# A change to a kernel

A Trainium2 kernel in raw Bass. Each change is traced through the code before it is run; then its result is given, and at the end why.

## The inputs

From the reference program:

~~~python
D_MODEL = 1024
BATCH = 1
SEQ = 256
DEPTH = 4
N_MIXERS = 3
N_LAYERS_A = (DEPTH + 2) // 3
N_LAYERS_B = (DEPTH + 1) // 3
N_LAYERS_C = DEPTH // 3
HEAD_DIM = 64
ROT_DIM = HEAD_DIM // 4
ROPE_THETA = 500000.0
NORM_EPS = 1e-6
NEG_INF = -1e30
Q_BLOCK = 128
DIFF_HEADS = D_MODEL // (2 * HEAD_DIM)
DIFF_QK_WIDTH = DIFF_HEADS * 2 * HEAD_DIM
DIFF_V_DIM = 2 * HEAD_DIM
DIFF_SUBLN_EPS = 1e-5
MOBA_HEADS = D_MODEL // HEAD_DIM
MOBA_BLOCK = 256
MOBA_TOPK = 3
NSA_HEADS = D_MODEL // HEAD_DIM
NSA_GROUPS = NSA_HEADS // 4
NSA_REP = NSA_HEADS // NSA_GROUPS
NSA_Q_BLOCK = 64
CMP_LEN = 32
CMP_STRIDE = 16
CMP_HIDDEN = 4 * HEAD_DIM
SLC_BLOCK = 64
SLC_TOPK = 16
WINDOW = 512
FORCED_SCORE = 1e9
NSA_KV_WIDTH = NSA_GROUPS * HEAD_DIM
NSA_IN_WIDTH = NSA_HEADS * HEAD_DIM + 6 * NSA_KV_WIDTH + 3 * NSA_HEADS
D_FF = 2816
DEPTH_2 = 2
RET_HEADS = D_MODEL // 128
RET_QK_DIM = 64
RET_V_DIM = 128
RET_QK = RET_HEADS * RET_QK_DIM
RET_V = RET_HEADS * RET_V_DIM
CHUNK = 128
N_MOD = 6
def setup_inputs(seed=0):
    out = dict(first_inputs(seed))
    for name, value in second_inputs(seed + 1).items():
        if name != "x":
            out[name + "_2"] = value
    return out
def setup_inputs(seed=0):
    import zlib
    import numpy as np
    out = dict(_drawn_inputs(seed))
    spreads = {}
    factors = {'b_ada_2': 8.0, 'norm1_2': 8.0, 'pool_scale_2': 8.0, 'norm2_2': 8.0, 'final_norm_2': 2.869}
    for name, (base, spread) in spreads.items():
        noise = np.random.default_rng([zlib.crc32(name.encode()), seed]).standard_normal(out[name].shape)
        drawn = base * np.exp(spread * noise) if base else spread * noise
        out[name] = jnp.asarray(drawn.astype(out[name].dtype))
    for name, factor in factors.items():
        out[name] = (out[name] * factor).astype(out[name].dtype)
    return out
~~~

## The kernel

This version passes the check below. Parts that the changes do not touch are left out, as marked.

~~~python
import math
from contextlib import ExitStack
import numpy as np
import concourse.bass as bass
from concourse import mybir
F32 = mybir.dt.float32
F32R = mybir.dt.float32r
BF16 = mybir.dt.bfloat16
ALU = mybir.AluOpType
ACT = mybir.ActivationFunctionType
AX = mybir.AxisListType
P = 128
D = 1024
S = 256
KC = D // P
FF = 2816
FC = FF // P
TW = 2048
NRAW = 4
HW = TW // 2
NSPLIT = 6
NEG = -1e30
SCALE = 0.125
class Queue:
    def __init__(self, sem):
        self.items, self.sem, self.n, self.met = [], sem, 0, {}
    def wait(self, *tokens):
        for t in tokens:
            if t is not None and isinstance(t[0], tuple):
                self.wait(*t)
            elif t is not None and self.met.get(t[0].name, 0) < t[1]:
                self.met[t[0].name] = t[1]
                self.items.append(lambda e, t=t: e.wait_ge(t[0], t[1]))
    def do(self, f):
        self.n += 1
        self.items.append(lambda e: f(e).then_inc(self.sem, 1))
        return (self.sem, self.n)
    def quiet(self, f):
        self.items.append(f)
    def dma(self, landed, out, src, **kw):
        landed.n += 16
        self.items.append(lambda e, s=landed.sem: e.dma_start(out, src, **kw).then_inc(s, 16))
        return (landed.sem, landed.n)
    def play(self, e):
        for f in self.items:
            f(e)
class Landing:
    def __init__(self, sem):
        self.sem, self.n = sem, 0
# ... lines 50 to 52 left out
    mask = np.concatenate([causal, np.zeros((P, P), np.float32), causal], 1)
# ... lines 54 to 61 left out
    def rope(theta, half):
        f = (np.float32(theta) ** (-np.arange(half, dtype=np.float32) / np.float32(half))).astype(np.float32)
        a = pos.astype(np.float32)[:, None] * f[None, :]
        return [np.asarray(g(a), np.float32).reshape(2, P, half).transpose(1, 0, 2).reshape(P, 2 * half)
                for g in (np.cos, np.sin)]
# ... lines 67 to 85 left out
SMALL = {}
# ... lines 87 to 91 left out
NSMALL = _at
def build(nc, a, out, mods, stop=None):
    ctx = ExitStack()
    with ctx:
        def sb(name, shape, dt=F32, where=ctx):
            return where.enter_context(nc.sbuf_tensor(name, shape, dt))
        def sem(name):
            return ctx.enter_context(nc.semaphore(name))
        RAW = [sb(f"RAW{i}", [P, TW]) for i in range(NRAW)]
        HI = [sb(f"HI{i}", [P, HW], F32R) for i in range(NSPLIT)]
        LO = [sb(f"LO{i}", [P, HW], F32R) for i in range(NSPLIT)]
        XH = sb("XH", [P, KC, S], F32R)
        XL = sb("XL", [P, KC, S], F32R)
        H = sb("H", [P, 2, D])
        G = [sb(f"G{i}", [P, D]) for i in range(4)]
        M = sb("M", [P, 2, D])
        JUNK = sb("JUNK", [P, D], BF16)
        CST = sb("CST", [P, NSMALL])
        ST = sb("ST", [P, 400])
        NH = sb("NH", [P, 16])
        ps = ctx.enter_context(nc.psum_tensor("ps", [P, 8, 512], F32))
        def cst(name):
            return CST[:, SMALL[name][0]:SMALL[name][1]]
        ident = cst("ident")
# ... lines 116 to 122 left out
        bank = [None] * 8
        stat_at = [0]
        m_free = [None, None]
        def stat(n=1):
            if stat_at[0] + n > 400:
                stat_at[0] = 0
            stat_at[0] += n
            return ST[:, stat_at[0] - n:stat_at[0]]
# ... lines 131 to 134 left out
        def load_more():
            while count["load"] < len(plan):
                i = count["load"]
                if i >= NRAW and (i - NRAW) not in released:
                    return
                sp.wait(raw_free[i % NRAW])
                for dst, src in plan[i][1]:
                    raw_token[i] = sp.dma(raw_landed[i % NRAW], dst(RAW[i % NRAW]), src)
                count["load"] += 1
        def release(i, token):
            raw_free[i % NRAW] = token
            released.add(i)
            load_more()
# ... lines 148 to 178 left out
        def take():
            n = count["taken"]
            load_more()
            prep_more()
            assert n in split_token, (n, count)
            count["taken"] += 1
            pe.wait(*split_token.pop(n))
            return n % NSPLIT
        def done(s, token):
            assert s == count["done"] % NSPLIT
            split_free[s] = token
            count["done"] += 1
        def take_raw():
            i = count["raw"]
            while plan[i][0] != "raw":
                i += 1
            count["raw"] = i + 1
            load_more()
            pe.wait(raw_token[i])
            return i
        def tile_ffn_in(w, jp, half):
            src = w[half * 512:(half + 1) * 512, :].rearrange("(c p) n -> p c n", p=P)
            views = []
            for gu in range(2):
                def dst(r, gu=gu):
                    return r[:, :].rearrange("p (c g n) -> p c g n", c=4, g=2)[:, :, gu, :]
                c0 = gu * FF + jp * 256
                views.append((dst, src[:, :, c0:c0 + 256]))
            return ("w", views, HW)
        def tile_rows(w, r0):
            return ("w", [(lambda r: r[:, :].rearrange("p (c n) -> p c n", c=2),
                           w[r0:r0 + 256, :].rearrange("(c p) n -> p c n", p=P))], HW)
        def tile_cols(w, c0, nw, half, kind="w", what=None):
            return (kind, [(lambda r: r[:, 0:4 * nw].rearrange("p (c n) -> p c n", c=4),
                            w[half * 512:(half + 1) * 512, c0:c0 + nw].rearrange("(c p) n -> p c n", p=P))],
                    2 * nw if what is None else what)
        def keep_clock(n, b):
            pe.wait(cst_token, bank[b])
            for _ in range(n):
                bank[b] = pe.do(lambda e: e.matmul(ps[:, b, 0:384], ident, cst("mask"), start=True, stop=True))
        g_free = [None] * 4
        g_at = [0]
        def gload(src, after=None, rows=1):
            i = g_at[0] % 4
            g_at[0] += 1
            assert g_free[i] != "open"
            pool.wait(g_free[i], after)
            src = src.partition_broadcast(P) if rows == 1 else src
            t = pool.dma(g_landed[i], G[i][:, :], src)
            g_free[i] = "open"
            return (i, t)
        def power(v, token, n=1):
            r = stat(n)
            pool.wait(token, nh_token)
            return r, pool.do(lambda e: e.tensor_tensor(r, v, NH[:, 0:n], ALU.pow))
        def rstd(ss, token, eps, n):
            v = stat(n)
            pool.wait(token)
            return power(v, pool.do(lambda e: e.tensor_scalar(v, ss, 1.0 / P, eps, ALU.mult, ALU.add)), n)
        junk = [None, None]
        sq_n = [0]
        def square(src, width, *tokens):
            ss = stat()
            u = sq_n[0] % 2
            sq_n[0] += 1
            act.wait(*tokens, junk[u])
            w = src.shape[1]
            sc = 1.0 if width is None else float(width) ** -0.5
            junk[u] = act.do(lambda e: e.activation(JUNK[:, u * 512:u * 512 + w], src, ACT.Square, scale=sc,
                                                    accum_out=ss))
            return ss, junk[u]
        def row_rstd(parts, eng):
            (s0, t0), (s1, t1) = parts
            v = stat()
            eng.wait(t0, t1)
            return power(v, eng.do(lambda e: e.tensor_scalar(v, s0, s1, 1e-6, ALU.add, ALU.add)))
        h_token = [[None, None], [None, None]]
        def part(x, h):
            return x[:, h * 512:(h + 1) * 512]
        def add_normed(t, g, coef, ready):
            stats, y = [None, None], [None, None]
            dve.wait(ready, g[1], m_free[t])
            def times(h):
                y[h] = dve.do(lambda e: e.scalar_tensor_tensor(
                    out=part(M[:, t, :], h), in0=ps[:, 4 + 2 * t + h, :], scalar=coef, in1=part(G[g[0]], h),
                    op0=ALU.mult, op1=ALU.mult))
            stats[0] = square(ps[:, 4 + 2 * t, :], D, ready)
            times(1)
            stats[1] = square(ps[:, 5 + 2 * t, :], D, y[1])
            dve.wait(stats[0][1])
            times(0)
            bank[4 + 2 * t], bank[5 + 2 * t] = y[0], stats[1][1]
            r, rt = row_rstd(stats, dve)
            def rest():
                dve.wait(rt, y[0])
                for h in range(2):
                    h_token[t][h] = dve.do(lambda e, h=h: e.scalar_tensor_tensor(
                        out=part(H[:, t, :], h), in0=part(M[:, t, :], h), scalar=r, in1=part(H[:, t, :], h),
                        op0=ALU.mult, op1=ALU.add))
                return y[0]
            return rest
        def add_gated(t, g, ready):
            dve.wait(ready, g[1], m_free[t])
            for h in range(2):
                y = dve.do(lambda e, h=h: e.tensor_tensor(part(M[:, t, :], h), ps[:, 4 + 2 * t + h, :],
                                                          part(G[g[0]], h), ALU.mult))
                bank[4 + 2 * t + h] = y
                dve.wait(y)
                h_token[t][h] = dve.do(lambda e, h=h: e.tensor_tensor(
                    part(H[:, t, :], h), part(H[:, t, :], h), part(M[:, t, :], h), ALU.add))
            return lambda: y
# ... lines 290 to 317 left out
        def flip_half(t, half, token):
            b = 2 * t + half
            pe.wait(token, cst_token, bank[b])
            for c in range(4):
                f = lambda e, c=c: e.transpose(ps[:, b, c * P:(c + 1) * P],
# ... lines 323 to 331 left out
        def rest_half(flipped):
            t, half, got, xh, hi = flipped
            dve.wait(hi, x_free[0])
            lo = dve.do(lambda e: e.tensor_tensor(XL[:, 4 * half:4 * half + 4, t * P:(t + 1) * P], got,
                                                  xh.bitcast(F32), ALU.subtract))
            bank[2 * t + half] = lo
            x_token[t][half] = (hi, lo)
        def joint(add, ready, gains, split_first=False, warm=True):
            add(0, ready[0])()
            m0 = normed(0, gains)()
# ... lines 342 to 357 left out
        def proj(w, blocks, evac):
            for n, (c0, nw) in enumerate(blocks):
# ... lines 360 to 393 left out
                evac(n, b, end)
        def rows_product(th, tl, chunks, groups, ready, hook=None):
            end = [None, None]
            for b in range(4, 8):
                pe.wait(bank[b])
            k0 = 0
            for n, size in enumerate(groups):
                slots = []
                for t in range(2):
                    for u in range(size):
# ... lines 404 to 406 left out
                        s = slots[u]
                        pe.wait(ready(k, t))
                        for x_, part_ in ((th(k, t), (HI, LO)), (tl(k, t), (HI,))):
                            for q in part_:
# ... lines 411 to 429 left out
        def ada_tile(i, k, half):
            A = ada_at["tensor"][:, k, :]
# ... lines 432 to 444 left out
        def ffn(w_in, w_out, phase, ada):
            AH = sb(f"AH{phase}", [P, FC, S], F32R, ph)
            AL = sb(f"AL{phase}", [P, FC, S], F32R, ph)
            SG = sb(f"SG{phase}", [P, 2, 2, S], F32, ph)
            AF = sb(f"AF{phase}", [P, 2, 2, S], F32, ph)
            ACC = sb(f"ACC{phase}", [P, 3, 512], F32, ph)
            ROW = sb(f"ROW{phase}", [1, 2, 512], F32, ph)
# ... lines 452 to 470 left out
            for jp in range(FC // 2):
# ... lines 472 to 494 left out
                i = jp % 2
                act.wait(tk, sg_free[i], phase_token)
                sg = act.do(lambda e, b=b, i=i: e.activation(SG[:, i], ps[:, b:b + 2, 0:S], ACT.Silu))
                dve.wait(sg, tk, af_free[i], phase_token)
                af = dve.do(lambda e, b=b, i=i: e.tensor_tensor(AF[:, i], SG[:, i], ps[:, b:b + 2, S:2 * S], ALU.mult))
                sg_free[i] = af
# ... lines 501 to 508 left out
            def hook(n):
                if n in (4, 8, 12) and n // 4 - 1 < len(ada):
                    ada_close(n // 4 - 1, n)
            return rows_product(lambda k, t: AH[:, k, t * P:(t + 1) * P],
                                lambda k, t: AL[:, k, t * P:(t + 1) * P], FC, [1] * 17 + [5], lambda k, t: tok[k // 2], hook)
        def plan_ffn(w_in, w_out, ada):
            for jp in range(FC // 2):
                plan.append(tile_ffn_in(w_in, jp, 0))
                plan.append(tile_ffn_in(w_in, jp, 1))
                if 1 <= jp <= 6 and (jp - 1) // 2 < len(ada):
                    q, half = (jp - 1) // 2, (jp - 1) % 2
                    l, blk = ada[q]
                    plan.append(tile_cols(a["w_ada_2"][l], blk * 512, 512, half, "ada", (q, half)))
            for n in range(FC // 2):
                plan.append(tile_rows(w_out, n * 256))
        def blocks_of(n):
            return [(c, min(512, n - c)) for c in range(0, n, 512)]
        def plan_proj(w, n):
            for c0, nw in blocks_of(n):
                plan.append(tile_cols(w, c0, nw, 0))
                plan.append(tile_cols(w, c0, nw, 1))
        def plan_rows(w):
            for r0 in range(0, w.shape[0], 256):
                plan.append(tile_rows(w, r0))
        rt_free = [None]
        def rope(src, dst, half, cos, sin, ready, dst_ready):
            nh = src.shape[2]
            n = 2 * nh * half
            R = [M[:, :, :].rearrange("p a b -> p (a b)")[:, j * n:(j + 1) * n]
# ... lines 538 to 540 left out
            x1, x2 = src[:, :, :, 0:half], src[:, :, :, half:2 * half]
            dve.wait(ready, rt_free[0], cst_token)
            for j, (x, f) in enumerate(((x1, cb), (x2, sb_), (x2, cb), (x1, sb_))):
                t = dve.do(lambda e, j=j, x=x, f=f: e.tensor_tensor(R[j], x, f, ALU.mult))
            dve.wait(t, dst_ready)
            dve.do(lambda e: e.tensor_tensor(dst[:, :, :, 0:half], R[0], R[1], ALU.subtract))
            t2 = dve.do(lambda e: e.tensor_tensor(dst[:, :, :, half:2 * half], R[2], R[3], ALU.add))
            rt_free[0] = t2
            return t, t2
        def turn_block(srcs, dst, ready, banks, after):
            n = len(srcs)
            pe.wait(ready, cst_token)
            for b in range(banks, banks + (n + 3) // 4):
                pe.wait(bank[b])
            for c, v in enumerate(srcs):
                f = lambda e, c=c, v=v: e.transpose(ps[:, banks + c // 4, (c % 4) * P:(c % 4 + 1) * P], v, ident)
                if c < n - 1:
                    pe.quiet(f)
            tk = pe.do(f)
            last = None
            act.wait(tk, after)
            for b in range((n + 3) // 4):
                m = min(4, n - 4 * b)
                got = ps[:, banks + b, 0:m * P].rearrange("p (c n) -> p c n", n=P)
                last = act.do(lambda e, b=b, m=m, got=got: e.activation(dst(4 * b, m), got, ACT.Copy))
                bank[banks + b] = last
            return last
        def attention(pairs, q_of, k_of, v_of, evac, ready, SB, PT, stats, kind="soft", DEC=None, lam=None,
                      tail=None):
            npair = len(pairs)
            s_tok, p_tok, pt_tok, tr_tok = {}, {}, {}, {}
            sb_free, pt_free = [None] * 3, [None, None]
            late = {}
            rec_tok = {}
            MX, NM, SM, RC, CF = stats
            def scores(i):
                b = 2 * (i % 2)
                pe.wait(ready, bank[b], bank[b + 1])
                for j in range(2):
                    h = pairs[i][j]
                    q, k = q_of(i, h), k_of(i, h)
                    if kind == "decay":
                        ops = ((0, 256, k(0, 128), q(0, 256)), (256, 128, k(128, 128), q(128, 128)))
                    else:
                        ops = ((0, 128, q(0, 128), k(0, 128)), (128, 256, q(128, 128), k(0, 256)))
                    for m, (c0, nw, x_, y_) in enumerate(ops):
                        f = lambda e, b=b, j=j, c0=c0, nw=nw, x_=x_, y_=y_, m=m: \
                            e.matmul(ps[:, b + j, c0:c0 + nw], x_, y_, start=True, stop=True)
                        if j == 1 and m == 1:
                            s_tok[i] = pe.do(f)
                        else:
                            pe.quiet(f)
            def soften(i):
                b, u = 2 * (i % 2), i % 3
                X = SB[:, u]
                if kind == "decay":
                    dve.wait(s_tok[i], sb_free[u], ready)
                    h0 = pairs[i][0]
                    p_tok[i] = dve.do(lambda e: e.tensor_tensor(X, ps[:, b:b + 2, 0:384], DEC[:, h0:h0 + 2, :], ALU.mult))
                    bank[b] = bank[b + 1] = p_tok[i]
                    return
                dve.wait(s_tok[i], sb_free[u], ready, cst_token)
                mk = cst("mask").unsqueeze(1).to_broadcast([P, 2, 384])
                t = dve.do(lambda e: e.tensor_tensor(X, ps[:, b:b + 2, 0:384], mk, ALU.add))
                bank[b] = bank[b + 1] = t
                dve.wait(t)
                dve.do(lambda e: e.tensor_reduce(MX[:, i, 0, :], X[:, :, 0:128], AX.X, ALU.max))
                t = dve.do(lambda e: e.tensor_reduce(MX[:, i, 1, :], X[:, :, 128:384], AX.X, ALU.max))
                dve.wait(t)
                t = dve.do(lambda e: e.tensor_scalar(NM[:, i], MX[:, i], -SCALE, None, ALU.mult))
                act.wait(t)
                for j in range(2):
                    for t_, (c0, c1) in enumerate(((0, 128), (128, 384))):
                        tk = act.do(lambda e, j=j, t_=t_, c0=c0, c1=c1: e.activation(
                            X[:, j, c0:c1], X[:, j, c0:c1], ACT.Exp, bias=NM[:, i, t_, j:j + 1],
                            scale=SCALE, accum_out=SM[:, i, t_, j:j + 1]))
                p_tok[i] = tk
            def recip(i):
                u = i % 3
                X = SB[:, u]
                if kind == "decay":
                    return
                dve.wait(p_tok[i])
                r = dve.do(lambda e: e.reciprocal(RC[:, i], SM[:, i]))
                rec_tok[i] = r
                if kind == "diff":
                    dve.wait(r, lam[1])
                    r = dve.do(lambda e: e.tensor_scalar(CF[:, i], RC[:, i, :, 1], lam[0], None, ALU.mult))
                    dve.wait(r)
                    for t_, (c0, c1) in enumerate(((0, 128), (128, 384))):
                        r = dve.do(lambda e, t_=t_, c0=c0, c1=c1: e.tensor_scalar(
                            X[:, 1, c0:c1], X[:, 1, c0:c1], CF[:, i, t_:t_ + 1], None, ALU.mult))
                    dve.wait(r)
                    for t_, (c0, c1) in enumerate(((0, 128), (128, 384))):
                        r = dve.do(lambda e, t_=t_, c0=c0, c1=c1: e.scalar_tensor_tensor(
                            out=X[:, 0, c0:c1], in0=X[:, 0, c0:c1], scalar=RC[:, i, t_, 0:1],
                            in1=X[:, 1, c0:c1], op0=ALU.mult, op1=ALU.add))
                    p_tok[i] = r
            def flip(i):
                u, v = i % 3, i % 2
                if kind == "decay":
                    pt_tok[i] = p_tok[i]
                    return
                nj = 1 if kind == "diff" else 2
                pe.wait(p_tok[i], bank[4], bank[5])
                for j in range(nj):
                    for c in range(3):
                        f = lambda e, j=j, c=c: e.transpose(ps[:, 4 + j, c * P:(c + 1) * P],
                                                            SB[:, u, j, c * P:(c + 1) * P], ident)
                        if j == nj - 1 and c == 2:
                            tk = pe.do(f)
                        else:
                            pe.quiet(f)
                sb_free[u] = tk
                act.wait(tk, pt_free[v])
                pt_tok[i] = act.do(lambda e: e.activation(PT[:, v, 0:nj, :], ps[:, 4:4 + nj, 0:384], ACT.Copy))
                bank[4] = bank[5] = pt_tok[i]
            def mix(i):
# ... lines 659 to 661 left out
                src = SB if kind == "decay" else PT
                nj = 1 if kind == "diff" else 2
                dv = P if kind in ("diff", "decay") else 64
                for j in range(nj):
                    for t in range(2):
                        o = ps[:, b, (t * nj + j) * dv:(t * nj + j + 1) * dv]
                        for m, kt in enumerate(range(t + 1)):
                            c0 = (0, 128, 256)[t + kt]
                            f = lambda e, o=o, j=j, c0=c0, kt=kt, t=t: e.matmul(
                                o, src[:, u, j, c0:c0 + P], v_of(i, pairs[i][j], kt),
                                start=(kt == 0), stop=(kt == t))
                            if j == nj - 1 and t == 1 and kt == 1:
                                tk = pe.do(f)
                            else:
                                pe.quiet(f)
                if kind == "decay":
                    sb_free[u] = tk
                else:
                    pt_free[u] = tk
                bank[b] = late[b] = evac(i, b, tk, rec_tok.get(i))
            def settle(b):
                if callable(late.get(b)):
                    bank[b] = late[b] = late[b]()
            for i in range(2):
                scores(i)
                soften(i)
            for i in range(npair):
                if i + 2 < npair:
                    scores(i + 2)
                recip(i)
                flip(i)
                if kind == "decay" and i >= 1:
                    mix(i - 1)
                if i + 2 < npair:
                    soften(i + 2)
                if i == npair - 1 and tail is not None:
                    tail()
                if kind != "decay" and i >= 1:
                    mix(i - 1)
            mix(npair - 1)
            settle(6 + npair % 2)
            settle(6 + (npair - 1) % 2)
            return bank[6 + (npair - 1) % 2]
        def turn_out(half, token):
            fl = [flip_half(t, half, token) for t in range(2)]
            for f in fl:
                rest_half(f)
        def out_product(chunks=8):
            e = rows_product(lambda k, t: XH[:, k, t * P:(t + 1) * P],
                             lambda k, t: XL[:, k, t * P:(t + 1) * P], chunks, [3, 5] if chunks == 8 else [4],
                             lambda k, t: x_token[t][k // 4])
            x_free[0] = e[1]
            return e
        def qkv_and_scores(w, n, TM, QT, KT, nrope, turns, more=None, st=None, turned=None):
            st = {} if st is None else st
            turned = [] if turned is None else turned
            def evac(i, b, tk):
                c0, nw = blocks_of(n)[i]
                act.wait(tk, phase_token)
                cp = act.do(lambda e: e.activation(TM[:, :, c0:c0 + nw], ps[:, b:b + 2, 0:nw], ACT.Copy))
                bank[b] = bank[b + 1] = cp
                st[i] = cp
                w_ = nrope(i)
                if w_:
                    v = TM[:, :, c0:c0 + w_].rearrange("p t (h d) -> p t h d", d=64)
                    r, r2 = rope(v, v, 8, cst("c8"), cst("s8"), cp, cp)
                    st[i] = r2
                if i >= 1:
                    turn_later(i - 1)
            def turn_later(i):
                if more is not None:
                    more(i)
                if i not in turns:
                    return
                srcs, dst = turns[i]
                for g in range(0, len(srcs), 8):
                    turned.append(turn_block(srcs[g:g + 8], lambda c, m, g=g: dst(c + g, m), st[i], 4, phase_token))
            proj(w, blocks_of(n), evac)
            turn_later(len(blocks_of(n)) - 1)
            return st, turned
        CS = sb("CS", [P, 8])
        ONE = sb("ONE", [P, 1])
        W2 = sb("W2", [P, 2, 2, 64])
        W2D = sb("W2D", [P, 2, 2, 64])
        PE2 = sb("PE2", [P, 2, 16])
        b_landed = [Landing(sem(f"s_b{i}")) for i in range(2)]
        pool.do(lambda e: e.memset(NH[:, :], -0.5))
        ones_token = nh_token = pool.do(lambda e: e.memset(ONE[:, :], 1.0))
        for t in range(2):
            hx = Landing(sem(f"s_h{t}"))
            h_token[t] = [sp.dma(hx, H[:, t, :], a["x"][0, t * P:(t + 1) * P, :])] * 2
        gains = (gload(a["norm_g"][0, 0, :]),)
        cst_token = act.dma(misc, CST[:, :], a["small"])
        cl = Landing(sem("s_c"))
        craw = pool.dma(cl, CS[:, :], a["c_2"][0, :].rearrange("(k p) -> p k", p=P), allow_slow_non_contiguous=True)
        act.wait(craw)
        c_token = act.do(lambda e: e.activation(CS[:, :], CS[:, :], ACT.Silu))
        for u in range(2):
            pool.dma(aux, W2D[:, :, u, :], a["nsa_cmp_w2"][0, 0].rearrange("(c p) d -> p c d", p=P))
        for kv in range(2):
            pool.dma(aux, W2[:, kv], a["nsa_cmp_w2"][0, kv].rearrange("(c p) d -> p c d", p=P))
            w2_token = pool.dma(aux, PE2[:, kv], a["nsa_cmp_pe"][0, kv].rearrange("(c l) d -> (l d) c", l=2), allow_slow_non_contiguous=True)
        fin, fout = a["ffn_w_in"], a["ffn_w_out"]
        mixers = [("diff", 0), ("moba", 0), ("nsa", 0), ("diff", 1)]
        steps = []
        blocks = [(l, b) for l in range(2) for b in range(12)]
# ... lines 768 to 774 left out
        for l in range(2):
            steps.append(("mix2", l))
            steps.append(("ffn2", l))
        if stop is not None:
            steps = steps[:stop]
        for s_ in steps:
# ... lines 781 to 794 left out
                    plan_rows(a[f"{kind}_w_out"][j])
            elif s_[0] == "mix2":
                l = s_[1]
                plan_proj(a["w_in_2"][l], 5632)
                plan_rows(a["w_pool_o_2"][l])
                plan_rows(a["w_ret_o_2"][l])
                plan_rows(a["w_out_2"][l])
            else:
                plan_ffn(a["w_ffn_in_2"][s_[1]], a["w_ffn_out_2"][s_[1]], [])
        load_more()
        phase_token = None
        ng = a["norm_g"]
        def mix_diff(i, j):
            TM = sb(f"TM{i}", [P, 2, 3072], F32, ph)
            QT = sb(f"QT{i}", [P, 8, S], F32, ph)
            KT = sb(f"KT{i}", [P, 8, S], F32, ph)
            SB = sb(f"SB{i}", [P, 3, 2, 384], F32, ph)
            PT = sb(f"PT{i}", [P, 2, 1, 384], F32, ph)
            stats = [sb(f"{n}{i}", [P, 8, 2, 2], F32, ph) for n in ("MX", "NM", "SM", "RC")]
            stats.append(sb(f"CF{i}", [P, 8, 2], F32, ph))
            LM = sb(f"LM{i}", [P, 4, 64], F32, ph)
            LS = sb(f"LS{i}", [P, 8], F32, ph)
            SG = sb(f"SGN{i}", [P, P], F32, ph)
            linit = 0.8 - 0.6 * math.exp(-0.3 * i)
            pool.wait(phase_token)
            pool.dma(misc2, SG[:, :], a["diff_subln"][j, :].partition_broadcast(P))
            lt = pool.dma(misc2, LM[:, :, :].rearrange("p a b -> p (a b)"),
                          a["diff_lambda"][j].rearrange("a b -> (a b)").partition_broadcast(P))
            def lam_ops():
                dve.wait(lt)
                t = dve.do(lambda e: e.tensor_tensor(LM[:, 0:4:2, :], LM[:, 0:4:2, :], LM[:, 1:4:2, :], ALU.mult))
                dve.wait(t)
                t = dve.do(lambda e: e.tensor_reduce(LS[:, 0:2], LM[:, 0:4:2, :], AX.X, ALU.add))
                act.wait(t)
                t = act.do(lambda e: e.activation(LS[:, 2:4], LS[:, 0:2], ACT.Exp))
                dve.wait(t)
                t = dve.do(lambda e: e.tensor_tensor(LS[:, 4:5], LS[:, 3:4], LS[:, 2:3], ALU.subtract))
                dve.wait(t)
                return dve.do(lambda e: e.tensor_scalar(LS[:, 5:6], LS[:, 4:5], -linit, None, ALU.add))
            def turns_for(n, dst, c0):
                srcs = [TM[:, t, c0 + c * P:c0 + (c + 1) * P] for t in range(2) for c in range(4)]
                def d(c, m):
                    t = c // 4
                    return dst[:, 4 * (n % 2):4 * (n % 2) + 4, t * P:(t + 1) * P]
                return srcs, d
            turns = {n: turns_for(n, QT if n < 2 else KT, n * 512) for n in range(4)}
            st, turned = qkv_and_scores(a["diff_w_in"][j], 3072, TM, QT, KT,
                                        lambda n: 512 if n < 4 else 0, turns)
            lt2 = lam_ops()
            pe.wait(st[4], st[5])
            def head(X):
                return lambda i, h: (lambda c0, n: X[(h % 2) * 64:(h % 2) * 64 + 64, h // 2, c0:c0 + n])
            def v_of(i, h, kt):
                return TM[:, kt, 2048 + (h // 2) * P:2048 + (h // 2 + 1) * P]
            ev = []
            dve.wait(lt)
            sg = dve.do(lambda e: e.tensor_scalar(SG[:, :], SG[:, :], 1.0 - linit, None, ALU.mult))
            def evac(n, b, tk, rec):
# ... lines 853 to 857 left out
                        JUNK[:, t * 512:t * 512 + P], ps[:, b, t * P:(t + 1) * P], ACT.Square,
                        accum_out=ss[:, t:t + 1]))
                r, rt = rstd(ss, junk[1], 1e-5, 2)
                def rest():
                    dve.wait(rt, sg, rt_free[0])
                    for t in range(2):
                        ev.append(dve.do(lambda e, t=t: e.scalar_tensor_tensor(
                            out=M[:, t, n * P:(n + 1) * P], in0=ps[:, b, t * P:(t + 1) * P], scalar=r[:, t:t + 1],
                            in1=SG[:, :], op0=ALU.mult, op1=ALU.mult)))
                    return ev[-1]
                return rest
            attention([(2 * n, 2 * n + 1) for n in range(8)], head(QT), head(KT), v_of, evac,
                      turned[-1], SB, PT, stats, "diff", lam=(LS[:, 5:6], lt2), tail=lambda: turn_out(0, ev[7]))
            turn_out(1, ev[-1])
            return out_product()
        def mix_moba(i, j):
            TM = sb(f"TM{i}", [P, 2, 3072], F32, ph)
            QT = sb(f"QT{i}", [P, 8, S], F32, ph)
            KT = sb(f"KT{i}", [P, 8, S], F32, ph)
            SB = sb(f"SB{i}", [P, 3, 2, 384], F32, ph)
            PT = sb(f"PT{i}", [P, 2, 2, 384], F32, ph)
            stats = [sb(f"{n}{i}", [P, 8, 2, 2], F32, ph) for n in ("MX", "NM", "SM", "RC")] + [None]
            def turns_for(n, dst, c0):
                srcs = [TM[:, t, c0 + c * P:c0 + (c + 1) * P] for t in range(2) for c in range(4)]
                def d(c, m):
                    t = c // 4
                    return dst[:, 4 * (n % 2):4 * (n % 2) + 4, t * P:(t + 1) * P]
                return srcs, d
            turns = {n: turns_for(n, QT if n < 2 else KT, n * 512) for n in range(4)}
            st, turned = qkv_and_scores(a["moba_w_in"][j], 3072, TM, QT, KT,
                                        lambda n: 512 if n < 4 else 0, turns)
            pe.wait(st[4], st[5])
            def head(X):
                return lambda i, h: (lambda c0, n: X[(h % 2) * 64:(h % 2) * 64 + 64, h // 2, c0:c0 + n])
            def v_of(i, h, kt):
                return TM[:, kt, 2048 + h * 64:2048 + (h + 1) * 64]
            RC = stats[3]
            ev = []
            def evac(n, b, tk, rec):
                dve.wait(tk, rt_free[0], rec)
                ev.append(dve.do(lambda e: e.tensor_tensor(
                    M[:, :, n * P:(n + 1) * P].rearrange("p t (h d) -> p t h d", d=64),
                    ps[:, b, 0:256].rearrange("p (t h d) -> p t h d", t=2, d=64),
                    RC[:, n].unsqueeze(3).to_broadcast([P, 2, 2, 64]), ALU.mult)))
                return ev[-1]
            attention([(2 * n, 2 * n + 1) for n in range(8)], head(QT), head(KT), v_of, evac,
                      turned[-1], SB, PT, stats, tail=lambda: turn_out(0, ev[3]))
            turn_out(1, ev[-1])
            return out_product()
        def mix_nsa(i, j):
            TM = sb(f"TM{i}", [P, 2, 2608], F32, ph)
            QT = sb(f"QT{i}", [P, 8, S], F32, ph)
            KSW = sb(f"KSW{i}", [P, 2, 4, S], F32, ph)
            KC = sb(f"KC{i}", [P, 4, 16], F32, ph)
            HK = sb(f"HK{i}", [P, 1, 2, 4, 32], F32, ph)
            HV = sb(f"HV{i}", [P, 2, 4, 4, 32], F32, ph)
            GS = sb(f"GS{i}", [P, 2, 16, 3], F32, ph)
            early = ExitStack()
            with early:
                XC = sb(f"XC{i}", [P, 2, 4, S], F32, early)
                E = sb(f"E{i}", [P, 2, 16, 4, 15], F32, early)
                DT = sb(f"DT{i}", [P, 2, 2, 512], F32, early)
                dve.wait(phase_token)
                z = dve.do(lambda e: e.memset(HV[:, :, :, :, :], 0.0))
                def q_turns(n):
                    srcs = [TM[:, t, n * 512 + c * P:n * 512 + (c + 1) * P] for t in range(2) for c in range(4)]
                    return srcs, lambda c, m: QT[:, 4 * n:4 * n + 4, (c // 4) * P:(c // 4 + 1) * P]
                def twice(c0, u):
                    return [DT[:, u, t, g * P:(g + 1) * P] for t in range(2) for g in range(4)]
                dt_free = [phase_token, phase_token]
                def double(c0, u, token):
                    pool.wait(token, dt_free[u])
                    for t in range(2):
                        tk = pool.do(lambda e, t=t: e.tensor_copy(
                            DT[:, u, t].rearrange("p (g u d) -> p g u d", g=4, u=2),
                            TM[:, t, c0:c0 + 256].rearrange("p (g d) -> p g d", g=4)
                            .unsqueeze(2).to_broadcast([P, 4, 2, 64])))
                    return tk
                def half_turn(c0, u, token, dst):
                    tk = double(c0, u, token)
                    turned.append(turn_block(twice(c0, u), lambda c, m: dst[:, :, (c // 4) * P:(c // 4 + 1) * P],
                                             tk, 4, phase_token))
                    dt_free[u] = turned[-1]
                def more(n):
                    if n == 2:
                        half_turn(1024, 0, st_[2], XC[:, 0])
                        half_turn(1280, 1, st_[2], XC[:, 1])
                    if n == 3:
                        half_turn(1536, 0, st_[3], KSW[:, 0])
                    if n == 4:
                        half_turn(2048, 1, st_[4], KSW[:, 1])
# ... lines 949 to 954 left out
                gs = act.do(lambda e: e.activation(GS[:, :, :, :].rearrange("p t h c -> p t (h c)"),
                                                   TM[:, :, 2560:2608], ACT.Sigmoid))
                dve.wait(turned[-1], phase_token, w2_token)
                for kv in range(2):
                    for odd in range(2):
# ... lines 960 to 1010 left out
            MC, SC, CC = (sb(f"{n}{i}", [P, 2, 16], F32, ph) for n in ("MC", "SC", "CC"))
            CG = sb(f"CG{i}", [P, 16, 2, 2], F32, ph)
            TP = sb(f"TP{i}", [P, 2, 2, 2, 64], F32, ph)
            cscope = ExitStack()
            with cscope:
                PC = sb(f"PC{i}", [P, 2, 16, 32], F32, cscope)
                PTC = sb(f"PTC{i}", [P, 8, P], F32, cscope)
                VB = sb(f"VB{i}", [P, 4, 4, 64], F32, cscope)
                dve.wait(kv_tok, cst_token)
                for g in range(4):
                    vb = dve.do(lambda e, g=g: e.tensor_tensor(
# ... lines 1022 to 1024 left out
                z = dve.do(lambda e: e.memset(PC[:, :, :, :], 0.0))
                pe.wait(kc, bank[4], bank[5], turned[-1])
                for h in range(16):
                    hs = slice(64 * (h % 2), 64 * (h % 2) + 64)
# ... lines 1029 to 1085 left out
            SB = sb(f"SB{i}", [P, 3, 2, 384], F32, ph)
            PT = sb(f"PT{i}", [P, 2, 2, 384], F32, ph)
            stats = [sb(f"{n}{i}", [P, 16, 2, 2], F32, ph) for n in ("MX", "NM", "SM", "RC")] + [None]
            RC = stats[3]
            def q_of(n, h):
                return lambda c0, w_: QT[(h % 2) * 64:(h % 2) * 64 + 64, h // 2, c0:c0 + w_]
            def k_of(n, h):
                return lambda c0, w_: KSW[(h % 2) * 64:(h % 2) * 64 + 64, n // 8, h // 4, c0:c0 + w_]
            def v_of(n, h, kt):
                c0 = (1792, 2304)[n // 8] + (h // 4) * 64
                return TM[:, kt, c0:c0 + 64]
# ... lines 1097 to 1113 left out
        def mix_second(l, middle):
            VV = sb(f"VV{l}", [P, 2, D], F32, ph)
            GW = sb(f"GW{l}", [P, 2, D], F32, ph)
            GA = sb(f"GA{l}", [P, 2, 2 * D], F32, ph)
            PI = sb(f"PI{l}", [P, 2, 512], F32, ph)
            QT = sb(f"Q2T{l}", [P, 4, S], F32, ph)
            KT = sb(f"K2T{l}", [P, 4, S], F32, ph)
            DEC = sb(f"DEC{l}", [P, 8, 384], F32, ph)
            WG = sb(f"WG{l}", [P, 4, P], F32, ph)
            PSC = sb(f"PSC{l}", [P, 4], F32, ph)
            bands = [gload(a["band"][:, k * D:(k + 1) * D], rows=P) for k in range(2)]
            pool.wait(phase_token)
            pool.dma(misc2, DEC[:, :, :].rearrange("p h n -> p (h n)"), a["decay"])
            pool.dma(misc2, WG[:, :, :], a["w_pool_grp_2"][l].rearrange("g i o -> i g o"))
# ... lines 1128 to 1132 left out
            with early:
                TQ = sb(f"TQ{l}", [P, 2, 2, 512], F32, early)
                def evac(n, b, tk):
                    act.wait(tk, phase_token)
                    src = ps[:, b:b + 2, :]
                    if n < 2:
# ... lines 1139 to 1152 left out
                    if 1 <= n <= 2:
                        m_ = n - 1
                        X = (QT, KT)[m_]
# ... lines 1156 to 1159 left out
            SB = sb(f"S2B{l}", [P, 3, 2, 384], F32, ph)
            PL = sb(f"PL{l}", [P, 4, S], F32, ph)
# ... lines 1162 to 1201 left out
                def rest():
                    dve.wait(rt, rt_free[0], got[5])
                    for q in range(4):
                        t, h = q // 2, 2 * n + q % 2
                        ev.append(dve.do(lambda e, q=q, t=t, h=h: e.scalar_tensor_tensor(
                            out=M[:, t, h * P:(h + 1) * P], in0=ps[:, b, q * P:(q + 1) * P], scalar=r[:, q:q + 1],
                            in1=GW[:, t, h * P:(h + 1) * P], op0=ALU.mult, op1=ALU.mult)))
                    return ev[-1]
# ... lines 1210 to 1220 left out
            for t in range(2):
                dve.wait(e[t], got[8], m_free[t])
                for h in range(2):
                    y_ = dve.do(lambda e, t=t, h=h: e.tensor_tensor(
                        part(M[:, t, :], h), GA[:, t, h * 512:(h + 1) * 512], ps[:, 4 + 2 * t + h, :], ALU.mult))
                    bank[4 + 2 * t + h] = y_
                    dve.wait(y_, pd[t])
                    y[t][h] = dve.do(lambda e, t=t, h=h: e.tensor_tensor(
                        part(M[:, t, :], h), part(M[:, t, :], h), GA[:, t, D + h * 512:D + (h + 1) * 512], ALU.add))
# ... lines 1230 to 1247 left out
        def mod_ready():
            return (mod_stored.sem, mod_stored.n)
        def ready_gains(gains):
            if len(gains) < 3:
                return gains
            g, sh, sc = gains
            dve.wait(g[1], sc[1])
            t = dve.do(lambda e: e.scalar_tensor_tensor(
                out=G[g[0]][:, :], in0=G[sc[0]][:, :], scalar=1.0, in1=G[g[0]][:, :], op0=ALU.add, op1=ALU.mult))
            g_free[sc[0]] = t
            return ((g[0], t), sh)
# ... lines 1259 to 1276 left out
                    def middle():
                        return gload(mods[l, (5 if s_[0] == "ffn2" else 2) * D:][0:D]), load_gains(nxt)
# ... lines 1279 to 1301 left out
        def _(e):
            sp.play(e)
        @block.scalar
        def _(e):
            act.play(e)
        @block.vector
        def _(e):
            dve.play(e)
        @block.gpsimd
        def _(e):
            pool.play(e)
        @block.tensor
        def _(e):
            pe.play(e)
_INS = ["x", "norm_g", "ffn_w_in", "ffn_w_out", "diff_w_in", "diff_w_out", "diff_lambda", "diff_subln",
# ... lines 1317 to 1319 left out
def kernel(**inputs):
# ... lines 1321 to 1324 left out
    for name in _INS:
        v = np.ascontiguousarray(inputs[name])
        arrays[f"in_{name}"] = v
        args[name] = nc.dram_tensor(f"in_{name}", v.shape, mybir.dt.from_np(v.dtype), kind="ExternalInput").ap()
    for name, v in zip(("small", "decay", "band"), shape_constants()):
        arrays[f"in_{name}"] = v
        args[name] = nc.dram_tensor(f"in_{name}", v.shape, F32, kind="ExternalInput").ap()
    out = nc.dram_tensor("out_0", (1, S, D), F32, kind="ExternalOutput").ap()
    mods = nc.dram_tensor("mods", (2, 6 * D), F32, kind="Internal").ap()
# ... lines 1334 to 1337 left out
~~~

## The check

Each version is built for the chip and then run in the instruction-level simulator with its race detector on. The run must end, and the outputs must be finite and agree with the reference within bounds. A version can fail by a data race, a semaphore race, a deadlock, NaN or inf, wrong values, a read of memory that it has not written, or a refusal by the build. The simulator fills memory that was never written with NaN and refuses most reads of bytes that still belong to an earlier tile.

## Change 1, to the kernel above

~~~diff
--- before.py
+++ after.py
@@ -566,7 +566,7 @@
                 bank[banks + b] = last
             return last
         def attention(pairs, q_of, k_of, v_of, evac, ready, SB, PT, stats, kind="soft", DEC=None, lam=None,
-                      tail=None):
+                      tail=None, mask_ops=None):
             npair = len(pairs)
             s_tok, p_tok, pt_tok, tr_tok = {}, {}, {}, {}
             sb_free, pt_free = [None] * 3, [None, None]
@@ -585,11 +585,24 @@
                         ops = ((0, 128, q(0, 128), k(0, 128)), (128, 256, q(128, 128), k(0, 256)))
                     for m, (c0, nw, x_, y_) in enumerate(ops):
                         f = lambda e, b=b, j=j, c0=c0, nw=nw, x_=x_, y_=y_, m=m: \
-                            e.matmul(ps[:, b + j, c0:c0 + nw], x_, y_, start=True, stop=True)
-                        if j == 1 and m == 1:
+                            e.matmul(ps[:, b + j, c0:c0 + nw], x_, y_, start=not (mask_ops and m), stop=not mask_ops,
+                                     skip_group_check=bool(mask_ops))
+                        if j == 1 and m == 1 and not mask_ops:
                             s_tok[i] = pe.do(f)
                         else:
                             pe.quiet(f)
+                if mask_ops:
+                    IB, MB, made = mask_ops
+                    pe.wait(made)
+                    for j in range(2):
+                        for c0 in (0, 256):
+                            f = lambda e, b=b, j=j, c0=c0: e.matmul(
+                                ps[:, b + j, c0:c0 + P], IB[:, :], MB[:, :], start=False, stop=True,
+                                skip_group_check=True)
+                            if j == 1 and c0 == 256:
+                                s_tok[i] = pe.do(f)
+                            else:
+                                pe.quiet(f)
             def soften(i):
                 b, u = 2 * (i % 2), i % 3
                 X = SB[:, u]
@@ -599,22 +612,28 @@
                     p_tok[i] = dve.do(lambda e: e.tensor_tensor(X, ps[:, b:b + 2, 0:384], DEC[:, h0:h0 + 2, :], ALU.mult))
                     bank[b] = bank[b + 1] = p_tok[i]
                     return
-                dve.wait(s_tok[i], sb_free[u], ready, cst_token)
-                mk = cst("mask").unsqueeze(1).to_broadcast([P, 2, 384])
-                t = dve.do(lambda e: e.tensor_tensor(X, ps[:, b:b + 2, 0:384], mk, ALU.add))
-                bank[b] = bank[b + 1] = t
-                dve.wait(t)
-                dve.do(lambda e: e.tensor_reduce(MX[:, i, 0, :], X[:, :, 0:128], AX.X, ALU.max))
-                t = dve.do(lambda e: e.tensor_reduce(MX[:, i, 1, :], X[:, :, 128:384], AX.X, ALU.max))
+                Y = ps[:, b:b + 2, 0:384] if mask_ops else X
+                if not mask_ops:
+                    dve.wait(s_tok[i], sb_free[u], ready, cst_token)
+                    mk = cst("mask").unsqueeze(1).to_broadcast([P, 2, 384])
+                    t = dve.do(lambda e: e.tensor_tensor(X, ps[:, b:b + 2, 0:384], mk, ALU.add))
+                    bank[b] = bank[b + 1] = t
+                    dve.wait(t)
+                else:
+                    dve.wait(s_tok[i], ready)
+                dve.do(lambda e: e.tensor_reduce(MX[:, i, 0, :], Y[:, :, 0:128], AX.X, ALU.max))
+                t = dve.do(lambda e: e.tensor_reduce(MX[:, i, 1, :], Y[:, :, 128:384], AX.X, ALU.max))
                 dve.wait(t)
                 t = dve.do(lambda e: e.tensor_scalar(NM[:, i], MX[:, i], -SCALE, None, ALU.mult))
-                act.wait(t)
+                act.wait(t, sb_free[u], ready)
                 for j in range(2):
                     for t_, (c0, c1) in enumerate(((0, 128), (128, 384))):
                         tk = act.do(lambda e, j=j, t_=t_, c0=c0, c1=c1: e.activation(
-                            X[:, j, c0:c1], X[:, j, c0:c1], ACT.Exp, bias=NM[:, i, t_, j:j + 1],
+                            X[:, j, c0:c1], Y[:, j, c0:c1], ACT.Exp, bias=NM[:, i, t_, j:j + 1],
                             scale=SCALE, accum_out=SM[:, i, t_, j:j + 1]))
                 p_tok[i] = tk
+                if mask_ops:
+                    bank[b] = bank[b + 1] = tk
             def recip(i):
                 u = i % 3
                 X = SB[:, u]
@@ -688,6 +707,8 @@
             for i in range(npair):
                 if i + 2 < npair:
                     scores(i + 2)
+                if i >= 1:
+                    settle(6 + (i - 1) % 2)
                 recip(i)
                 flip(i)
                 if kind == "decay" and i >= 1:
@@ -804,6 +825,12 @@
         load_more()
         phase_token = None
         ng = a["norm_g"]
+        def mask_parts(i):
+            IB = sb(f"IB{i}", [P, P], BF16, ph)
+            MB = sb(f"MB{i}", [P, P], BF16, ph)
+            act.wait(phase_token, cst_token)
+            act.do(lambda e: e.activation(IB[:, :], ident, ACT.Copy))
+            return IB, MB, act.do(lambda e: e.activation(MB[:, :], cst("mask")[:, 0:P], ACT.Copy))
         def mix_diff(i, j):
             TM = sb(f"TM{i}", [P, 2, 3072], F32, ph)
             QT = sb(f"QT{i}", [P, 8, S], F32, ph)
@@ -815,6 +842,7 @@
             LM = sb(f"LM{i}", [P, 4, 64], F32, ph)
             LS = sb(f"LS{i}", [P, 8], F32, ph)
             SG = sb(f"SGN{i}", [P, P], F32, ph)
+            mask_ops = mask_parts(i)
             linit = 0.8 - 0.6 * math.exp(-0.3 * i)
             pool.wait(phase_token)
             pool.dma(misc2, SG[:, :], a["diff_subln"][j, :].partition_broadcast(P))
@@ -867,7 +895,7 @@
                     return ev[-1]
                 return rest
             attention([(2 * n, 2 * n + 1) for n in range(8)], head(QT), head(KT), v_of, evac,
-                      turned[-1], SB, PT, stats, "diff", lam=(LS[:, 5:6], lt2), tail=lambda: turn_out(0, ev[7]))
+                      turned[-1], SB, PT, stats, "diff", lam=(LS[:, 5:6], lt2), mask_ops=mask_ops, tail=lambda: turn_out(0, ev[7]))
             turn_out(1, ev[-1])
             return out_product()
         def mix_moba(i, j):
~~~

### Trace

1. The hunks in order.
 - `attention` gains `mask_ops=None`.
 - `scores`: start/stop flags change, and four extra matmuls go into banks b and b+1 at columns 0:128 and 256:384.
 - `soften`: reductions and Exp read PSUM (`Y`) when `mask_ops` is set. The DVE masked add goes away, `act` waits for `sb_free[u]` and `ready`, and `bank[b]` becomes the last Exp token.
 - Main loop: an extra `settle(6 + (i - 1) % 2)` before `recip(i)`, for every kind.
 - `mask_parts`: bf16 tiles IB and MB, 256 B per partition each.
 - `mix_diff` calls it and passes the result on.

2. Flags without `mask_ops` (moba, nsa, decay). `not (None and m)` is True and `not None` is True, so start=True, stop=True and `skip_group_check=False`. `s_tok` is still taken at j=1, m=1. These are the old instructions.

3. Flags with `mask_ops`, pair 0, j=0, bank 0. For m=0, `mask_ops and 0` is 0, so start=True on columns 0:128. For m=1 the start is False on columns 128:384. Does m=1 add onto old data there? The Trainium skill's PSUM page says a first matmul clears the written bits of the whole 2 KiB bank over the quadrants written, and that a later matmul without it overwrites where the bit is clear. The output of m=0 is 128 partitions (`q(0, 128)` gives 128 columns of the stationary operand), so all four quadrants are cleared and m=1 overwrites. Bank 1 (j=1) gets its own start. No stale scores remain.

4. The mask matmuls. The bits of 0:128 and 256:384 are now set, so start=False adds. The product is IBᵀ·MB = MB, since IB is the identity. `mask` is `[causal, zeros, causal]`, so 0 and 256 are the right offsets and 128:256 needs nothing. Does bf16 hurt? -1e30 is in bf16 range, and the 0 and 1 entries are exact. 0·(-1e30) is zero, not NaN. An open entry gets +0 and a masked one about -1e30, so Exp gives 0. Both operands are bf16 [128,128] in SBUF, legal for TensorE, and N=128 lies in one bank.

5. Order on PE. Score matmuls for j=0 use partitions 0:64, those for j=1 use 64:128, and they write different banks. The mask matmuls, with 128 rows, follow on the same banks. The same page states that matmuls start and complete in program order. The two row tiles of one mode never share a bank here. `s_tok[i]` sits on the last matmul, j=1, c0=256, so it covers all eight.

6. IB and MB: who writes them? ACT does, after `act.wait(phase_token, cst_token)`. The token of the second copy is `made`; its count implies the first copy's increment too. PE waits for `made`. `cst("mask")[:, 0:P]` is the first causal block. Both tiles live in `ph`, like SB, and the phase token covers the old bytes.

7. Space. Diff's phase tiles: 24576+8192+8192+9216+3072+512+64+1024+32+512 = 55392 B, and with IB and MB 55904 B. The moba phase, which fits already, takes 24576+16384+9216+6144+512 = 56832 B over the same permanent tiles. Growth stays below a phase that builds.

8. `soften` with `mask_ops`, removed waits. The old DVE wait had `s_tok[i]`, `sb_free[u]`, `ready` and `cst_token`. The new DVE wait keeps `s_tok[i]` and `ready`. DVE writes only MX and NM here, indexed by i, and `ready` (an ACT token behind `phase_token`) covers the memory. It no longer reads CST. `sb_free[u]` moved to `act`, which is now X's first writer. Pair 3, u=0: `sb_free[0]` is the PE transpose of pair 0, which waited for `p_tok[0]`, the last DVE write of X in `recip(0)`. The DVE reads of `X[:, 1]` end with that same instruction. X is therefore free before Exp(3). Pairs 0 to 2 find None, and `ready` stands there.

9. Reads of PSUM. The two reductions read banks b and b+1; each has one PSUM input. `dve.wait(t)` on the second token counts the first. NM follows, then ACT waits for NM's token, so both reductions are over before Exp reads the same banks: no DVE against ACT collision. Meanwhile DVE goes on to the other bank pair (2,3 for pair 1). Exp reads fp32 PSUM and writes fp32 SBUF.

10. Does PE overwrite bank 0 too early? `bank[b] = bank[b + 1] = tk` is the last of four Exps. `scores(2)` does `pe.wait(ready, bank[b], bank[b + 1])` before writing banks 0 and 1. The last pairs: 6 uses banks 0,1 and 7 uses 2,3. The tail at i=7 runs `flip_half(t, 0)` on banks 0 and 2 with `pe.wait(token, cst_token, bank[b])`, after both `soften` calls in build order. The new tokens are seen.

11. The new `settle`. Trip i=1: settle(6), and `mix(0)` has not been built, so `late` has no entry. Trip 2: settle(7), `mix(1)` not yet built, nothing. Trip 3: settle(6) emits rest(0) on DVE before `recip(3)`. Trip 7 emits rest(4). Does `tail`'s `ev[7]` shift? Each rest appends two entries, in order 0,1,2,3,..., so entry 7 is rest(3), t=1: columns up to 512 of M. It exists by trip 7, because settle(7) at trip 6 emits rest(3). The lines of `mix` that choose b are partly left out; the printed final settles agree with b = 6 + i % 2. The `bank[6]` token is then the DVE read, and the later mix has it.

12. Decay with the earlier settle: at trip 3 rest(0) waits for `rt`, `rt_free[0]` and `got[5]`. All were emitted before, or the rest would have failed at the final settles too; whether `got[5]` exists at this point turns on left-out lines, but only `recip`, a no-op for decay, and `flip` lie between the new place and `mix(2)`. For moba the evac returns a plain token and `callable` is False. Nsa's evac is left out.

13. Deadlock? Each wait names a token made earlier in the build, each queue plays in build order, and added waits (`sb_free`, `made`, `rt`) follow this. Rest(0) at trip 3 needs squares behind Exp(3) on ACT; Exp(3) needs NM(3), emitted on DVE in trip 1, before rest(0). No cycle.

14. Weighing: no fault was found on the printed lines. The riskiest access is the start=False matmul on 128:384, closed by the start of m=0 clearing the whole bank. The next is Exp reading PSUM directly, closed by `bank[b] = bank[b + 1] = tk`. A remaining risk is the treatment of the group flags, for which `skip_group_check` is set. The forecast is a pass.

Verdict before the run: it passes the check (chance of passing: 84 in 100).

### Result

The version passed the check.

## Why change 1 passed

A near version was refused by the build:

~~~text
AssertionError: ran out of SBUF while allocating tensor PL0 (dt.float32[128, 4, 256]); need 4096B, have 3808B (base=225536, top=229344)
  line 1359, in kernel: build(nc, args, out, mods)
  line 1308, in build: e, (g1, gains) = mix_second(l, middle)
  line 1186, in mix_second: PL = sb(f"PL{l}", [P, 4, S], F32, ph)
  line 97, in sb: return where.enter_context(nc.sbuf_tensor(name, shape, dt))
~~~

From that version to this one (the hunks that bear on the fault; 4 others are left out):

~~~diff
--- before.py
+++ after.py
@@ -586,12 +586,13 @@
                     for m, (c0, nw, x_, y_) in enumerate(ops):
                         f = lambda e, b=b, j=j, c0=c0, nw=nw, x_=x_, y_=y_, m=m: \
-                            e.matmul(ps[:, b + j, c0:c0 + nw], x_, y_, start=True, stop=not mask_on_pe,
-                                     skip_group_check=mask_on_pe)
-                        if j == 1 and m == 1 and not mask_on_pe:
+                            e.matmul(ps[:, b + j, c0:c0 + nw], x_, y_, start=not (mask_ops and m), stop=not mask_ops,
+                                     skip_group_check=bool(mask_ops))
+                        if j == 1 and m == 1 and not mask_ops:
                             s_tok[i] = pe.do(f)
                         else:
                             pe.quiet(f)
-                if mask_on_pe:
-                    pe.wait(mask_token)
+                if mask_ops:
+                    IB, MB, made = mask_ops
+                    pe.wait(made)
                     for j in range(2):
                         for c0 in (0, 256):
@@ -632,5 +633,5 @@
                             scale=SCALE, accum_out=SM[:, i, t_, j:j + 1]))
                 p_tok[i] = tk
-                if mask_on_pe:
+                if mask_ops:
                     bank[b] = bank[b + 1] = tk
             def recip(i):
@@ -765,6 +766,4 @@
         W2D = sb("W2D", [P, 2, 2, 64])
         PE2 = sb("PE2", [P, 2, 16])
-        IB = sb("IB", [P, P], BF16)
-        MB = sb("MB", [P, P], BF16)
         b_landed = [Landing(sem(f"s_b{i}")) for i in range(2)]
         pool.do(lambda e: e.memset(NH[:, :], -0.5))
@@ -830,4 +826,10 @@
         phase_token = None
         ng = a["norm_g"]
+        def mask_parts(i):
+            IB = sb(f"IB{i}", [P, P], BF16, ph)
+            MB = sb(f"MB{i}", [P, P], BF16, ph)
+            act.wait(phase_token, cst_token)
+            act.do(lambda e: e.activation(IB[:, :], ident, ACT.Copy))
+            return IB, MB, act.do(lambda e: e.activation(MB[:, :], cst("mask")[:, 0:P], ACT.Copy))
         def mix_diff(i, j):
             TM = sb(f"TM{i}", [P, 2, 3072], F32, ph)
@@ -841,4 +843,5 @@
             LS = sb(f"LS{i}", [P, 8], F32, ph)
             SG = sb(f"SGN{i}", [P, P], F32, ph)
+            mask_ops = mask_parts(i)
             linit = 0.8 - 0.6 * math.exp(-0.3 * i)
             pool.wait(phase_token)
~~~

The tightest place is space, in a phase that the mask tiles do not serve. The message gives `PL0` 4096 B needed and 3808 B left (229344 - 225536), a shortfall of 288 B. The near version held `IB = sb("IB", [P, P], BF16)` and `MB` for the whole kernel, 2 × 256 = 512 B per partition. The passing version allocates them in `mask_parts` with `ph`, only for `mix_diff`. By the same count, `mix_second` then has 3808 + 512 = 4320 B at `PL0`, 224 B to spare. That rule comes from the message and the code.

A second line matters: `start=not (mask_ops and m)`. The near version had `start=True` for m=1 too. By the Trainium skill's page on PSUM, such a matmul clears the written bits of the whole bank over its quadrants. The mask matmul with `start=False` on columns 0:128 would then overwrite those scores instead of adding. The build refused that version first, so this is not run. In the passing version only m=0 clears, m=1 overwrites clear columns, and the mask adds. PSUM reuse is held by `bank[b] = bank[b + 1] = tk`, which `scores(i + 2)` waits for.

On a chip. No chip run of this version is shown, and a pass in the simulator leaves that open.

The trace in hindsight. Step 3 decided the values: one start per bank, so 128:384 is overwritten and the mask adds. Step 7 decided space; recounted, 55392 + 512 = 55904 B against 56832 B for moba, both over the same permanent tiles. It did not name `mix_second` as the tightest phase, but `ph` keeps the new tiles out of it. The settle trips in step 11 recount correctly: rest(3) at trip 6 supplies `ev[7]`. Steps 11 and 12 leaned partly on left-out lines, `mix`'s choice of b and `got[5]`; the pass settles for the check that the earlier settle is harmless, as well as step 14's doubt about the group flags.

To carry over. When a change adds small SBUF tiles, check which scope holds them and add them to the fullest phase that scope spans. When a matmul is to add onto part of a PSUM bank, check that no start matmul on that bank and those quadrants comes between the first write and the add.
